# A change to a kernel

A Trainium2 kernel in raw Bass. Each change is traced through the code before it is run; then its result is given, and at the end why.

## The inputs

From the reference program:

~~~python
D_MODEL = 1024
BATCH = 1
SEQ = 512
DEPTH = 2
RMS_EPS = 1e-6
SSD_D_INNER = D_MODEL
SSD_HEAD_DIM = 64
SSD_HEADS = SSD_D_INNER // SSD_HEAD_DIM
SSD_GROUPS = 2
SSD_HEADS_PER_GROUP = SSD_HEADS // SSD_GROUPS
SSD_STATE = 128
SSD_CONV = 4
SSD_CONV_DIM = SSD_D_INNER + 2 * SSD_GROUPS * SSD_STATE
SSD_CHUNK = 128
SSD_NORM_EPS = 1e-5
RET_HEADS = 4
RET_QK_DIM = D_MODEL // 2
RET_V_DIM = D_MODEL
RET_QK_HEAD = RET_QK_DIM // RET_HEADS
RET_V_HEAD = RET_V_DIM // RET_HEADS
RET_CHUNK = 128
ROPE_BASE = 10000.0
IN_WIDTHS = (SSD_D_INNER, SSD_CONV_DIM, SSD_HEADS, RET_QK_DIM, RET_QK_DIM, RET_V_DIM, RET_V_DIM)
IN_PROJ_DIM = SSD_D_INNER + SSD_CONV_DIM + SSD_HEADS + 2 * RET_QK_DIM + 2 * RET_V_DIM
MIX_WIDTH = SSD_D_INNER + RET_V_DIM
RWKV_HEAD = 64
RWKV_HEADS = D_MODEL // RWKV_HEAD
RWKV_DECAY_LORA = 64
RWKV_A_LORA = 64
RWKV_GATE_LORA = 160
RWKV_LN_EPS = 64e-5
MOE_GROUPS = 4
MOE_EXPERTS_PER_GROUP = 4
MOE_EXPERTS = MOE_GROUPS * MOE_EXPERTS_PER_GROUP
~~~

The reference program's inputs, by name, type and shape:

~~~text
x: float32 [1, 512, 1024]
norm_mix_w: float32 [2, 1024]
norm_ffn_w: float32 [2, 1024]
norm_final_w: float32 [1024]
w_in_e: float32 [1, 1024, 5648]
ssd_conv_w: float32 [1, 4, 1536]
ssd_conv_b: float32 [1, 1536]
ssd_dt_bias: float32 [1, 16]
ssd_a_log: float32 [1, 16]
ssd_d: float32 [1, 16]
ssd_norm_w: float32 [1, 1024]
w_out_e: float32 [1, 2048, 1024]
rw_mu: float32 [1, 6, 1024]
rw_wr: float32 [1, 1024, 1024]
rw_wk: float32 [1, 1024, 1024]
rw_wv: float32 [1, 1024, 1024]
rw_wo: float32 [1, 1024, 1024]
rw_w0: float32 [1, 1024]
rw_w1: float32 [1, 1024, 64]
rw_w2: float32 [1, 64, 1024]
rw_a0: float32 [1, 1024]
rw_a1: float32 [1, 1024, 64]
rw_a2: float32 [1, 64, 1024]
rw_g1: float32 [1, 1024, 160]
rw_g2: float32 [1, 160, 1024]
rw_kk: float32 [1, 1024]
rw_ka: float32 [1, 1024]
rw_rk: float32 [1, 16, 64]
rw_lnx_w: float32 [1, 1024]
rw_lnx_b: float32 [1, 1024]
moe_wg: float32 [2, 1024, 4]
moe_bg: float32 [2, 4]
moe_we: float32 [2, 1024, 16]
moe_be: float32 [2, 16]
moe_w1: float32 [2, 16, 1024, 512]
moe_w3: float32 [2, 16, 1024, 512]
moe_w2: float32 [2, 16, 512, 1024]
~~~

## The kernel

This version passes the check below. Parts that the changes do not touch are left out, as marked.

~~~python
from contextlib import ExitStack
import concourse.bass as bass
import numpy as np
from concourse import mybir
ALU = mybir.AluOpType
ACT = mybir.ActivationFunctionType
F32 = mybir.dt.float32
I32 = mybir.dt.int32
U32 = mybir.dt.uint32
AX = mybir.AxisListType
P = 128
SEQ, D = 512, 1024
NT = SEQ // P
KD = D // P
HALF = 512
DEPTH = 2
RMS_EPS = 1e-6
S_HEADS, S_HD, S_GROUPS, S_N, S_CONV = 16, 64, 2, 128, 4
S_HPG = S_HEADS // S_GROUPS
XBC_BLOCKS = (D + 2 * S_GROUPS * S_N) // P
XPAD = SEQ + S_CONV - 1
R_HEADS, R_QK, R_V = 4, 128, 256
MOV = 4
W_HEADS, W_HD, W_LORA, G_LORA = 16, 64, 64, 160
LN_EPS = 64e-5
LOG_DECAY = -float(np.exp(-0.5))
GROUPS, EPG = 4, 4
EXPERTS, FF = GROUPS * EPG, 512
# ... lines 29 to 39 left out
TABLE = MAX_VISITS + 2
ROUTER_ROWS = 32
ROUTED = GROUPS + EXPERTS
# ... lines 43 to 48 stand in the diff
K0 = Q0 + R_HEADS * R_QK
V0 = K0 + R_HEADS * R_QK
G0 = V0 + D
# ... lines 52 to 54 left out
HK = KD // 2
# ... lines 56 to 65 left out
def shape_constants():
    i = np.arange(P)
    f = np.float32
    ident = np.eye(P)
    upto = (i[:, None] <= i[None, :])
    before = (i[:, None] < i[None, :])
    after = (i[:, None] > i[None, :])
# ... lines 73 to 83 left out
    common = np.concatenate([ident, upto, before, after, same_half, half_sel, visit, np.ones((P, P)), fold, slot_of, row_of, iota16, np.tile(head, (P, 1)), more, expert_step, row_half, -2 * visit - 1], 1).astype(f)
# ... lines 85 to 88 left out
    half = R_QK // 2
# ... lines 90 to 95 left out
C_IDENT, C_UPTO, C_BEFORE, C_AFTER, C_SAME = (P * n for n in range(5))
C_HALF = 5 * P
C_VISIT = C_HALF + 2
C_ONES = C_VISIT + TABLE
C_FOLD = C_ONES + P
C_SLOT = C_FOLD + GROUPS + EXPERTS
# ... lines 102 to 116 left out
    def __init__(self, engine, sem):
        self.engine, self.sem, self.n = engine, sem, 0
    def add(self, ins):
        ins.then_inc(self.sem, 1)
        self.n += 1
        return self.n
# ... lines 123 to 127 left out
    def wait(self, n=None):
# ... lines 129 to 132 left out
class Trunk:
    def __init__(self, nc):
        self.nc, self.phase_semaphores = nc, []
    def semaphore(self, name):
        self.phase_semaphores.append(self.nc.alloc_semaphore(name))
        return self.phase_semaphores[-1]
# ... lines 139 to 151 left out
    def load(self, sp):
        for j in range(4):
            sp.dma_start(self.room13[:, 1, 2 * j:2 * j + 2], self.w13[0, j]).then_inc(self.s_w13[j], 16)
        for j in range(2):
            sp.dma_start(self.room2[:, 1, 2 * j:2 * j + 2], self.w2[0, j]).then_inc(self.s_w2[j], 16)
class Norm:
    def __init__(self, t, tag, w_col, xn, ut, ms, banks, used=(None,) * NT, ffn=False):
        self.t, self.w_col, self.xn, self.ut, self.ms, self.banks, self.used = t, w_col, xn, ut, ms, banks, used
        self.s_ms, self.s_root, self.s_inv = (t.semaphore(f"{tag}_{n}") for n in ("ms", "root", "inverse"))
        self.s_part, self.s_copied = (t.semaphore(f"{tag}_{n}") for n in ("partial_logits", "logits_copied")) if ffn else (None, None)
        self.s_xn, self.s_tr, self.s_ev = (t.semaphore(f"{tag}_{n}") for n in ("xn", "transposed", "evacuated"))
    def mean_square(self, dve, m):
        t = self.t
        t.nc.vector.tensor_tensor_reduce(self.xn[:, m, :], t.h[:, m, :], t.h[:, m, :],
                                         1.0 / D, 0.0, ALU.mult, ALU.add, self.ms[:, m:m + 1]).then_inc(self.s_ms, 1)
    def root(self, act, m):
        act.wait_ge(self.s_ms, m + 1)
        self.t.nc.scalar.activation(self.ms[:, m:m + 1], self.ms[:, m:m + 1], ACT.Sqrt, bias=self.t.eps[:, 0:1]).then_inc(self.s_root, 1)
    def squares(self, act, m, ready, count):
        act.wait_ge(ready, count)
        self.t.nc.scalar.activation(self.xn[:, m, :], self.t.h[:, m, :], ACT.Square, accum_out=self.ms[:, m:m + 1]).then_inc(self.s_ms, 1)
    def root_of_sum(self, act, m):
        act.wait_ge(self.s_ms, m + 1)
        self.t.nc.scalar.activation(self.ms[:, m:m + 1], self.ms[:, m:m + 1], ACT.Sqrt, bias=self.t.eps[:, 0:1], scale=1.0 / D).then_inc(self.s_root, 1)
    def inverse(self, dve, m):
        dve.wait_ge(self.s_root, m + 1)
        self.t.nc.vector.reciprocal(self.ms[:, m:m + 1], self.ms[:, m:m + 1]).then_inc(self.s_inv, 1)
    def scale(self, act, m):
        act.wait_ge(self.s_inv, m + 1)
        self.t.nc.scalar.activation(self.xn[:, m, :], self.t.h[:, m, :], ACT.Copy, scale=self.ms[:, m:m + 1]).then_inc(self.s_xn, 1)
    def store(self, sp, layer):
        t = self.t
        for m in range(NT):
            sp.wait_ge(self.s_xn, m + 1)
            sp.dma_start(t.xrows[m * P:(m + 1) * P, :], self.xn[:, m, :]).then_inc(t.s_rows[layer], 16)
# ... lines 187 to 203 left out
    def scale_on_vector(self, dve, m):
        dve.wait_ge(self.s_inv, m + 1)
        self.t.nc.vector.tensor_scalar(self.xn[:, m, :], self.t.h[:, m, :], self.ms[:, m:m + 1], None, ALU.mult).then_inc(self.s_xn, 1)
# ... lines 207 to 214 left out
    def copy_parts(self, act, first, last):
        act.wait_ge(self.s_part, last)
        self.t.nc.scalar.activation(self.t.parts[:, first * P:last * P], self.t.bank[PARTS[first]][:, first * P:last * P], ACT.Copy).then_inc(self.s_copied, 1)
# ... lines 218 to 233 left out
        sem = lambda n: t.semaphore(f"combine{layer}_{n}")
        self.s_row = [sem(f"row{i}") for i in range(2 * NT)]
        self.s_mask, self.s_masked, self.s_spread, self.s_turned, self.s_kept, self.s_part, self.s_add = (
            sem(n) for n in ("mask", "masked", "spread", "turned", "kept", "last_part", "added"))
# ... lines 238 to 245 left out
        self.pos, self.n_all, self.turned, self.y, self.y2 = pos, n_all, turned, y, y2
# ... lines 247 to 250 left out
        slots = lambda blocks: wide(t.common[:, C_SLOT:C_SLOT + 32 * blocks].rearrange("p (s r) -> p s r", s=blocks).unsqueeze(1), P, NT, blocks, 32)
# ... lines 252 to 272 left out
        ch.add(nc.vector.scalar_tensor_tensor(out=self.rel[0], in0=self.gone, scalar=float(FAR), in1=self.pos[:, :, :], op0=ALU.mult, op1=ALU.add))
# ... lines 274 to 322 left out
        for half in range(2):
# ... lines 324 to 328 left out
    def __init__(self, t, c, tag, w_col, xn, ut, layer, rows, w_next):
        self.t, self.w_next = t, w_next.rearrange("(k p) n -> p k n", p=P)
        ms = c.enter_context(t.nc.sbuf_tensor(f"{tag}_ms", [P, NT], F32))
        self.norm = Norm(t, tag, w_col, xn, ut, ms, Combine.PAIRS)
        self.rows = Combine(t, layer, rows)
    def sync(self, sp):
        t = self.t
        sp.wait_ge(self.rows.s_row[2 * NT - 1], 16)
        for half in range(2):
            sp.dma_start(t.ring[half][:, :, :], self.w_next[:, :, half * HALF:(half + 1) * HALF]).then_inc(t.s_wr[half], 16)
# ... lines 339 to 353 left out
    def tensor(self, pe):
        for m in range(NT):
            self.norm.transposes(pe, m)
class FirstNorm:
# ... lines 358 to 361 left out
        ms = c.enter_context(t.nc.sbuf_tensor("mix0_ms", [P, NT], F32))
        self.norm = Norm(t, "mix0", t.col("mix0"), xn, ut, ms, [(2 * m, 2 * m + 1) for m in range(NT)])
        self.root_table = c.enter_context(t.nc.sbuf_tensor("mix0_root_table", [P, 1], F32))
        self.s_eps = t.semaphore("eps_set")
    def sync(self, sp):
# ... lines 367 to 370 left out
        for what in self.LOADS:
# ... lines 372 to 379 left out
            else:
                slot = int(what[1])
                kh, c0 = ((0, 2 * HALF), (1, 2 * HALF), (0, 0), (0, HALF))[slot]
                sp.dma_start(t.ring[slot // 2][:, slot % 2 * HK:(slot % 2 + 1) * HK, :], win[:, kh * HK:(kh + 1) * HK, X0 + c0:X0 + c0 + HALF]
                             ).then_inc(t.s_win[slot], 16)
    def scalar(self, act):
        t, a, norm = self.t, self.a, self.norm
        act.dma_start(t.common[:, :], a["common"]).then_inc(t.s_const, 16)
# ... lines 388 to 393 left out
    def vector(self, dve):
        t, norm = self.t, self.norm
        for i, eps in enumerate((RMS_EPS, 1e-5, LN_EPS)):
            t.nc.vector.memset(t.eps[:, i:i + 1], eps).then_inc(self.s_eps, 1)
        for m in range(NT):
# ... lines 399 to 409 stand in the diff
        for m in range(NT):
            self.norm.transposes(pe, m)
        pe.wait_ge(self.norm.s_ev, 2 * NT)
def in_proj_phase(t, a, xn, ut, s2, s3, s4, parts, xbc, xc, z, g, v, q, k, dt, bt, qr, kr, qt, kt, kd, tmp, a_dt, cum, ecum, ea):
    nc = t.nc
    win = a["w_in_e"][0].rearrange("(k p) n -> p k n", p=P)
    slots = [t.ring[i // 2][:, i % 2 * HK:(i % 2 + 1) * HK, :] for i in range(4)]
    early, late = slice(0, HALF // 2), slice(HALF // 2, SEQ)
    left = {"P1": ut[:, 0:HK, early], "P2": ut[:, HK:KD, early], "P3": s4, "P4": ut[:, HK:KD, late],
            "P5": ut[:, 0:HK, late], "P6": s2, "P7": s3}
    right = {"P1": "11", "P5": "12", "P3": "22", "P2": "21", "P6": "22", "P7": "11", "P4": "21"}
    steps = [("first", 0, None, 0), ("bands", 0, None, 0)] + [("x", 0, None, m) for m in range(NT)]
    for p in range(len(PAIRS)):
        for i, (prod, half) in enumerate((prod, half) for prod in PRODUCTS for half in range(2)):
# ... lines 424 to 434 left out
    made = {s: i + 1 for i, s in enumerate(s for s in steps if s[0] != "cum")}
    copied = {s: i + 1 for i, s in enumerate(s for s in steps if s[0] not in ("first", "cum") and s[2] not in ("P2", "P3", "P7"))}
    summed = {s: i + 1 for i, s in enumerate(("sum", p, c, half) for p in range(len(PAIRS)) for c in ("11", "12", "22") for half in range(2))}
    place = {0: {"11": 2, "12": 3, "22": 0, "21": 1}}
    for p in range(1, len(PAIRS)):
        old = place[p - 1]
        place[p] = {"11": old["12"], "12": old["22"], "22": old["11"], "21": old["21"]}
    loads = [0] * 4
    loaded = {("x", 0): 16, ("x", 1): 16}
# ... lines 444 to 446 left out
        for part in ("11", "12", "22", "21"):
# ... lines 448 to 460 left out
    def banks(p):
        return [(t.bank[6 * (p % 2) + half], t.bank[2 + half], t.bank[4 + half]) for half in range(2)]
    with ExitStack() as c:
        s_parts = t.semaphore("in_dt_parts")
        s_pe = t.semaphore("in_group")
        s_ev = t.semaphore("in_evacuated")
        s_add = t.semaphore("in_sums_added")
        s_left = t.semaphore("in_token_sums")
        s_t = t.semaphore("in_weight_sums")
        s_pad = t.semaphore("in_pad")
        s_dve = t.semaphore("in_dve")
        s_conv = t.semaphore("in_conv")
        s_silu = t.semaphore("in_silu")
# ... lines 474 to 480 left out
        block = c.enter_context(nc.Block())
# ... lines 482 to 484 left out
            def load(p, part):
                i, j = int(part[0]) - 1, int(part[1]) - 1
                kind, c0 = PAIRS[p][j]
                slot = place[p][part]
                sp.dma_start(slots[slot], win[:, i * HK:(i + 1) * HK, FIRST_COL[kind] + c0:FIRST_COL[kind] + c0 + HALF]).then_inc(t.s_win[slot], 16)
# ... lines 490 to 679 left out
                def landed(n):
                    pool.wait_ge(t.s_win[place[p][n]], loaded[(p, n)])
# ... lines 682 to 774 left out
    s4 = src[:, :, :].rearrange("p m (h d) -> p m h d", h=R_HEADS)
# ... lines 776 to 781 left out
        x1, x2, y1, y2 = s4[:, m, :, 0:h], s4[:, m, :, h:], d4[:, m, :, 0:h], d4[:, m, :, h:]
# ... lines 783 to 788 left out
        y1, y2 = d4[:, m, :, 0:h], d4[:, m, :, h:]
# ... lines 790 to 795 left out
        s_tr = t.semaphore("row_transposed")
        block = c.enter_context(nc.Block())
        @block.tensor
        def _(pe):
            for n, (m, b) in enumerate(todo):
                for j in range(4):
                    mm = nc.tensor.transpose(t.bank[n][:, j * P:(j + 1) * P], xc[:, 4 * b + j, m * P:(m + 1) * P], t.ident)
                mm.then_inc(s_tr, 1)
        @block.scalar
        def _(act):
            for n, (m, b) in enumerate(todo):
                if b == 0:
                    act.wait_ge(s_tr, n + 1)
                    nc.scalar.activation(xs[:, m, 0:HALF], t.bank[n][:, :], ACT.Copy)
        @block.vector
        def _(dve):
            for n, (m, b) in enumerate(todo):
                if b:
                    dve.wait_ge(s_tr, n + 1)
                    nc.vector.tensor_copy(xs[:, m, HALF:D], t.bank[n][:, :])
        @block.gpsimd
        def _(pool):
            nc.gpsimd.memset(t.zero[:, :], 0.0)
def retention_phase(t, qt, kt, kd, v, g, s, state, yraw, y, a_dt, mov):
    nc = t.nc
    gamma = [1.0 - 2.0 ** (-5.0 - h) for h in range(R_HEADS)]
    with ExitStack() as c:
# ... lines 823 to 827 left out
        s_raw = t.semaphore("ret_raw")
# ... lines 829 to 832 left out
        ss = c.enter_context(nc.sbuf_tensor("ret_ss", [P, NT, R_HEADS], F32))
        block = c.enter_context(nc.Block())
# ... lines 835 to 866 left out
            def root(act, m):
                act.wait_ge(s_ms, R_HEADS * (m + 1))
                nc.scalar.activation(ss[:, m, :], ss[:, m, :], ACT.Sqrt, bias=t.eps[:, 0:1]).then_inc(s_rt, 1)
# ... lines 870 to 898 left out
        def _(dve):
# ... lines 900 to 906 left out
            def inverse(m):
                dve.wait_ge(s_rt, m + 1)
                nc.vector.reciprocal(ss[:, m, :], ss[:, m, :]).then_inc(s_rs, 1)
            def norm(m):
                dve.wait_ge(s_rs, m + 1)
                for h in range(R_HEADS):
                    hs = slice(h * R_V, (h + 1) * R_V)
                    nc.vector.scalar_tensor_tensor(out=y[:, m, hs], in0=yraw[:, m, hs], scalar=ss[:, m, h:h + 1],
                                                   in1=g[:, m, hs], op0=ALU.mult, op1=ALU.mult)
            for m in range(NT):
# ... lines 917 to 935 left out
                if m:
                    squares(m - 1)
                if m >= 2:
                    inverse(m - 2)
            inverse(NT - 2)
# ... lines 941 to 947 stand in the diff
    nh = NT * S_HEADS
    with ExitStack() as c:
        s_seg = t.semaphore("ssd_segments")
        s_e = t.semaphore("ssd_decays")
        s_cb = t.semaphore("ssd_scores")
        s_cbm = t.semaphore("ssd_scores_masked")
# ... lines 954 to 959 left out
        s_h = t.semaphore("ssd_state")
        s_t = t.semaphore("ssd_y_read")
        s_dve = t.semaphore("ssd_dve")
        s_pool = t.semaphore("ssd_pool")
        s_skip = t.semaphore("ssd_skip")
# ... lines 965 to 975 stand in the diff
                m, gr = steps[u]
                if u >= MOV:
                    pe.wait_ge(s_mov, S_HPG * (u - MOV + 1))
                for i in range(2):
                    if u:
# ... lines 981 to 996 stand in the diff
                    pe.wait_ge(s_t, u - 1)
                for h in range(S_HPG):
                    mm = nc.tensor.matmul(t.bank[5 + u % 2][:, h * S_HD:(h + 1) * S_HD], e[:, u % 2, h, :],
                                          xdt[:, u % 2, h * S_HD:(h + 1) * S_HD], start=True, stop=True)
                if m + 1 < NT:
                    if u:
                        pe.wait_ge(s_h, u)
                    mm = nc.tensor.matmul(t.bank[7][:, :], bt[:, m, gr * P:(gr + 1) * P], xde[:, u % 2, :], start=True, stop=True)
                if m:
                    pe.wait_ge(s_h, u - 1)
# ... lines 1007 to 1012 stand in the diff
                m, gr = steps[u]
                act.wait_ge(s_gate, u + 1)
                nc.scalar.activation(y1[:, u % 2, :], y[:, m, gr * w:(gr + 1) * w], ACT.Square, accum_out=ss[:, u:u + 1]).then_inc(s_ms, 1)
            for u, (m, gr) in enumerate(steps):
                if u >= 2:
                    act.wait_ge(s_y, u - 1)
                for i in range(2):
                    act.wait_ge(s_seg, 2 * u + i + 1)
                    nc.scalar.activation(e[:, u % 2, 4 * i:4 * i + 4, :].rearrange("p h n -> p (h n)"), t.bank[i][:, :], ACT.Exp).then_inc(s_e, 1)
                if u + MOV < len(steps):
                    for h in range(S_HPG):
# ... lines 1024 to 1029 stand in the diff
                squares(act, u)
            act.wait_ge(s_ms, len(steps))
            nc.scalar.activation(ss[:, :], ss[:, :], ACT.Sqrt, bias=t.eps[:, 1:2], scale=1.0 / w).then_inc(s_rs, 1)
            act.wait_ge(s_rs, 2)
# ... lines 1034 to 1040 stand in the diff
            for u, (m, gr) in enumerate(steps):
                c0 = m * S_HEADS + gr * S_HPG
                x = xs[:, m, gr * w:(gr + 1) * w].rearrange("p (h d) -> p h d", h=S_HPG)
                xd = xdt[:, u % 2, :].rearrange("p (h d) -> p h d", h=S_HPG)
# ... lines 1045 to 1051 left out
                if 0 < m < NT - 1:
                    pool.wait_ge(s_h, u - 1)
                    nc.gpsimd.tensor_tensor(decayed[:, gr, :].rearrange("p (h d) -> p h d", h=S_HPG),
                                            state[:, gr, :].rearrange("p (h d) -> p h d", h=S_HPG),
# ... lines 1056 to 1061 stand in the diff
            def tail(u):
                m, gr = steps[u]
                c0 = m * S_HEADS + gr * S_HPG
                gs = slice(gr * w, (gr + 1) * w)
# ... lines 1066 to 1070 left out
                if m + 1 < NT:
                    if m:
                        dve.wait_ge(s_dec, u - 1)
                        nc.vector.tensor_tensor(state[:, gr, :], decayed[:, gr, :], t.bank[7][:, :], ALU.add).then_inc(s_h, 1)
                    else:
                        nc.vector.tensor_copy(state[:, gr, :], t.bank[7][:, :]).then_inc(s_h, 1)
                if m:
# ... lines 1078 to 1081 left out
                    nc.vector.tensor_tensor(yy, yy, t.bank[5 + u % 2][:, :], ALU.add).then_inc(s_t, 1)
                else:
                    nc.vector.tensor_tensor(yy, xs[:, m, gs], t.bank[5 + u % 2][:, :], ALU.add).then_inc(s_t, 1)
                dve.wait_ge(s_t, u + 1)
                nc.vector.tensor_tensor(y[:, m, gs], yy, z[:, m, gs], ALU.mult).then_inc(s_gate, 1)
            for u in range(len(steps)):
# ... lines 1088 to 1094 stand in the diff
                if u:
                    tail(u - 1)
            tail(len(steps) - 1)
            dve.wait_ge(s_rs, 1)
            nc.vector.reciprocal(ss[:, :], ss[:, :]).then_inc(s_rs, 1)
            dve.wait_ge(s_rs, 2)
# ... lines 1101 to 1193 stand in the diff
    chain.link(nc.vector.tensor_tensor(cand, x, wide(mx.unsqueeze(2), *shape), ALU.is_equal))
    chain.link(nc.vector.scalar_tensor_tensor(out=cand, in0=cand, scalar=-32.0, in1=wide(iota.unsqueeze(1), *shape),
                                              op0=ALU.mult, op1=ALU.add))
    chain.link(nc.vector.tensor_reduce(least, cand, AX.X, ALU.min))
    chain.link(nc.vector.tensor_tensor(onehot, cand, wide(least.unsqueeze(2), *shape), ALU.is_equal))
def ffn_norm(t, c, layer, banks, used):
    A = views(t, AT_FFN, [("ut", (KD, SEQ)), ("xn", (NT, D)), ("padded", (NT * ROUTED // EPG * PADDED,)), ("parts", (SEQ,))])
    t.parts = A["parts"]
    t.padded = A["padded"].rearrange("p (m g e) -> p m g e", m=NT, e=PADDED)
    return Norm(t, f"ffn{layer}", t.col(f"ffn{layer}"), A["xn"], A["ut"], t.ffn_ms, banks, used, ffn=True)
def moe(t, a, layer, first, ending):
# ... lines 1205 to 1211 left out
    A = views(t, AT_FFN, [("ut", (KD, SEQ)), ("xn", (NT, D))])
# ... lines 1213 to 1217 left out
    ut, bank = A["ut"], t.bank
# ... lines 1219 to 1221 left out
    with ExitStack() as c:
        sem = lambda n: t.semaphore(f"moe{layer}_{n}")
        s_exp, s_route, s_pick, s_prefix, s_rank = (sem(n) for n in ("exp", "route", "picked", "prefixes", "ranked"))
# ... lines 1225 to 1232 left out
        s_used, s_h, s_silu, s_u = sem("w13_used"), sem("hidden"), sem("silu"), sem("gated")
# ... lines 1234 to 1242 left out
        place = sb("place", [P, NT, lists * EPG])
# ... lines 1244 to 1249 left out
        prod, over = (sb(n, [P, NT, EXPERTS]) for n in ("prod", "over"))
# ... lines 1251 to 1253 left out
        counted = sb("counted", [P, 2, UNIT_LISTS])
# ... lines 1255 to 1273 left out
        after = ending(t, c)
        ending_rows = after.rows
        ending_rows.bind(A["ut"], pos, n_all, views(t, AT_ROWS, [("turned", (4, SEQ))])["turned"], b["y"], b["y2"])
        block = c.enter_context(nc.Block())
        halves = t.xrows.rearrange("r (h n) -> (r h) n", h=2)
        large_rows, small_rows = t.xg[0:REGION, :], t.xg[REGION:REGION + MAX_VISITS * SMALL, :]
        before, ones = t.common[:, C_BEFORE:C_BEFORE + P], t.common[:, C_ONES:C_ONES + P]
# ... lines 1281 to 1747 left out
    low, top = slice(0, W_LORA), slice(W_LORA, P)
# ... lines 1749 to 1753 left out
        sem = lambda n: t.semaphore(f"rw_{n}")
        s_w = [sem(f"weights{i}") for i in range(2)]
        s_lora, s_gate = sem("lora_loaded"), sem("gate_loaded")
        s_scaled, s_tanh = sem("mix_scaled"), sem("tanh")
        s_xj, s_pe, s_ev, s_one, s_dve = sem("mix"), sem("group"), sem("evacuated"), sem("one_minus_mu"), sem("proj_dve")
# ... lines 1759 to 1761 left out
        first = Diagonal(t, "rw", u)
        block = c.enter_context(nc.Block())
# ... lines 1764 to 1862 left out
            def evacuate(i, dst, func, rows=P, bias=0.0):
                act.wait_ge(s_pe, i + 1)
                kw = {} if func is ACT.Copy else {"bias": bias}
                nc.scalar.activation(dst, t.bank[i % BANKS][0:rows, :], func, **kw).then_inc(s_ev, 1)
# ... lines 1867 to 1980 left out
                nc.vector.scalar_tensor_tensor(out=kkn[:, b, :], in0=k[:, b, :], scalar=t.col("kk")[:, b:b + 1], in1=root,
                                               op0=ALU.mult, op1=ALU.mult).then_inc(s_inv, 1)
# ... lines 1983 to 2023 left out
    def __init__(self, t, tag, u):
        self.t, self.u = t, u
        self.s_product, self.s_evacuated = t.semaphore(f"{tag}_diagonal"), t.semaphore(f"{tag}_diagonal_evacuated")
        self.s_step, self.s_solved = t.semaphore(f"{tag}_elimination"), t.semaphore(f"{tag}_solved")
        self.turned, self.solved = (u[n].rearrange("p (c n) -> p c n", c=B32) for n in ("turned", "solved"))
# ... lines 2029 to 2040 left out
    def evacuate(self, act, banks):
        act.wait_ge(self.s_product, 1)
        for rr in range(2):
            self.t.nc.scalar.activation(self.u["diag"][:, rr * HALF:(rr + 1) * HALF], self.t.bank[banks[rr]][:, :], ACT.Copy).then_inc(self.s_evacuated, 1)
# ... lines 2045 to 2054 left out
        part = self.u["diag"][:, 0:n * w].rearrange("p (i c) -> p i c", i=n)
# ... lines 2056 to 2067 left out
            t.semaphore(f"{tag}_{n}") for n in ("norm", "centred", "squares", "var", "root", "bonus_v", "y_done"))
# ... lines 2069 to 2090 left out
    def scale(self, m):
        nc = self.t.nc
        self.dve.wait_ge(self.s_rt, self.begun(m) + 1)
        self.ch.link(nc.vector.reciprocal(self.var[:, m, :], self.var[:, m, :]))
        self.ch.link(nc.vector.tensor_tensor(self.heads(self.y[:, m, :]), self.heads(self.y[:, m, :]), self.per_head(self.var[:, m, :]), ALU.mult))
# ... lines 2096 to 2114 left out
    steps = [(m, p) for m in range(NT) for p in range(2)]
# ... lines 2116 to 2127 left out
    half = lambda rr: slice(64 * rr, 64 * rr + 64)
    quarter = lambda i: slice(B * i, B * i + B)
    with ExitStack() as c:
        sem = lambda n: t.semaphore(f"scan_{n}")
# ... lines 2132 to 2138 left out
        s_up, s_up_e, s_y, s_y_e, s_st = (sem(n) for n in ("update", "update_added", "y", "y_evacuated", "state"))
        block = c.enter_context(nc.Block())
# ... lines 2141 to 2461 left out
    LAST = NT - 1
    with ExitStack() as c:
        sem = lambda n: t.semaphore(f"out_{n}")
        s_tr, s_ev, s_pe, s_add = sem("transposed"), sem("evacuated"), sem("product"), sem("added")
        normed = HeadNorm(t, c, "out", y, v, g, lnw, lnb, sq, keep)
        norm = ffn_norm(t, c, 1, [(2 * (m % 2), 1 + 2 * (m % 2)) for m in range(NT)], (None, None, 0, 1))
        block = c.enter_context(nc.Block())
        @block.sync
        def _(sp):
            sp.wait_ge(normed.s_y, 1)
            first.load(sp)
            norm.store(sp, 1)
        @block.gpsimd
        def _(pool):
            normed.squares(pool, LAST)
# ... lines 2477 to 2516 left out
            def evacuate(m):
                for i in range(2):
                    act.wait_ge(s_tr, 2 * m + i + 1)
                    nc.scalar.activation(mt[:, 4 * i:4 * i + 4, m * P:(m + 1) * P],
                                         t.bank[2 * (m % 2) + i][:, :].rearrange("p (k n) -> p k n", k=4), ACT.Copy).then_inc(s_ev, 1)
# ... lines 2522 to 2573 left out
    low = views(t, RING, [("tt0", (D,)), ("tt1", (D,)), ("t", (HALF,)), ("inv0", (D,)), ("sa", (HALF,))])
    high = views(t, at_kkn, [("diag", (D,)), ("turned", (D,)), ("solved", (D,)), ("inv_t0", (D,))]
                 + [(f"{n}{rr}", (HALF,)) for n in ("ak", "rb", "rk") for rr in range(2)] + [("lt", (8 * 96,))])
# ... lines 2577 to 2599 left out
    def tensor(self, pe):
        pass
# ... lines 2602 to 2647 left out
AT_FFN = 32832
RING = 2 * KD * HALF
def trunk(nc, a, out):
    with ExitStack() as c:
        t = Trunk(nc)
        sb = lambda name, shape, dt=F32: c.enter_context(nc.sbuf_tensor(name, shape, dt))
# ... lines 2654 to 2664 left out
        t.arena = sb("arena", [P, ARENA])
        t.bank = [c.enter_context(nc.psum_tensor(f"bank{i}", [P, HALF], F32)) for i in range(8)]
        t.ident = t.common[:, C_IDENT:C_IDENT + P]
# ... lines 2668 to 2674 stand in the diff
        t.s_layer0 = c.enter_context(nc.semaphore("layer0_loaded"))
        t.s_wr = [c.enter_context(nc.semaphore(f"w_r_loaded{i}")) for i in range(2)]
        t.s_clear = c.enter_context(nc.semaphore("slots_cleared"))
        t.xg, t.xrows = a["xg"], a["xrows"]
        ring = views(t, 0, [("r0", (KD, HALF)), ("r1", (KD, HALF))])
        t.ring = [ring["r0"], ring["r1"]]
        at = RING
        A = views(t, at, [("ut", (KD, SEQ)), ("xbc", (XBC_BLOCKS, XPAD)), ("xc", (XBC_BLOCKS, SEQ)), ("z", (NT, D)), ("g", (NT, D)),
# ... lines 2683 to 2685 left out
        at_ut, at_xbc = at, at + KD * SEQ
# ... lines 2687 to 2694 left out
        low = views(t, at_tmp, [("s2", (HK, SEQ // 2)), ("s3", (HK, SEQ // 2))])
        s4 = t.zero[:, :].rearrange("p (k n) -> p k n", k=HK)
# ... lines 2697 to 2700 left out
        xs = views(t, at_ut, [("xs", (NT, D))])["xs"]
# ... lines 2702 to 2704 left out
        yr = views(t, at_xc, [("yr", (NT, D))])["yr"]
        yraw = views(t, 0, [("yraw", (NT, D))])["yraw"]
        S3 = views(t, at_xbc, [("mov", (MOV, S_HPG * P)), ("y1", (2, HALF)), ("cbm", (2, P))])
        retention_phase(t, qt, kt, R["kd"], A["v"], A["g"], T["s"], T2["state"], yraw, yr, A["a_dt"], S3["mov"])
# ... lines 2709 to 2722 stand in the diff
        moe(t, a, 0, first, lambda t, c: CombinedNorm(t, c, "mix1", t.col("mix1"), xn1, ut1, 0, rows0, a["rw_wr"][0]))
        first = rwkv(t, a)
        F = views(t, 0, [("y", (NT, D)), ("free", (NT, D)), ("rows", (2 * NT, D))])
        moe(t, a, 1, first, lambda t, c: CombinedFinal(t, c, a, out, t.zero, F["rows"], F["y"]))
def kernel(**inputs):
# ... lines 2728 to 2735 left out
    common, layer0 = shape_constants()
# ... lines 2737 to 2767 left out
~~~

## The check

Each version is built for the chip and then run in the instruction-level simulator with its race detector on. The run must end, and the outputs must be finite and agree with the reference within bounds. A version can fail by a data race, a semaphore race, a deadlock, NaN or inf, wrong values, a read of memory that it has not written, or a refusal by the build. The simulator fills memory that was never written with NaN and refuses most reads of bytes that still belong to an earlier tile. The race detector takes semaphore waits and drains, with what follows from them, as order. Queue order serves between TensorE's matmuls and transposes, except in the row-tile case below; on another engine it does not order a compute instruction's write after an earlier compute instruction's read, whatever the distance. It also counts as data races, when nothing orders them, two engines on one PSUM bank and 32-partition quadrant, reads included; two matmuls from different row tiles of one tiling mode into one bank and quadrant; and two Pool instructions in which different Q7 cores both read or both write the same 16 partitions, the cores being counted from each operand's start partition. A wait on an engine's compute instruction covers its earlier compute instructions. Most reads of SBUF or PSUM bytes last written under another tensor's name are refused, padding included.

## Change 1, to the kernel above

~~~diff
--- before.py
+++ after.py
@@ -43,6 +43,7 @@
 PADDED = 3 * EPG - 2
 PARTS, LOGITS = (5, 5, 5, 6), 4
 AT_W13 = 0
+AT_W2_FREE = AT_W13 + 2 * KD * 2 * FF + 2 * FF // P * D - D
 Z0, X0 = 0, D
 DT0 = X0 + XBC_BLOCKS * P
 Q0 = DT0 + S_HEADS
@@ -399,11 +400,11 @@
             dve.wait_ge(t.s_x[m], 16)
             norm.mean_square(dve, m)
             norm.inverse(dve, m)
-            if m == 1:
+            if m == 2:
                 dve.wait_ge(t.s_const, 2 * 16)
-            if m:
-                norm.evacuate(dve, m - 1)
-        norm.evacuate(dve, NT - 1)
+                norm.evacuate(dve, 0)
+        for m in range(1, NT):
+            norm.evacuate(dve, m)
         dve.wait_ge(norm.s_ev, 2 * NT)
     def tensor(self, pe):
         pe.wait_ge(self.t.s_const, 2 * 16)
@@ -941,7 +942,201 @@
             squares(NT - 1)
             inverse(NT - 1)
             norm(NT - 1)
-def ssd_phase(t, xc, xs, bt, z, dt, a_dt, mov, ecum, e, xdt, xde, state, decayed, y1, cbm, y, next_weights):
+class OutProjection:
+    ORDER = [("P1", 0), ("P1", 1), ("P5", 0), ("P5", 1), ("P3", 0), ("P3", 1), ("P2", 0), ("P2", 1), ("P6", 0), ("P6", 1), ("P7", 0), ("P7", 1),
+             ("P4", 0), ("P4", 1)]
+    LAST = ORDER[:10] + [("P7", 0), ("P4", 0), ("P7", 1), ("P4", 1)]
+    SOURCES = 2
+    TURNED = (6, 7)
+    GOES_TO = {"P1": "11", "P5": "22", "P3": "12", "P2": "11", "P6": "12", "P7": "22", "P4": "21"}
+    def __init__(self, t, c, a, y, yr, mt, early_sums, late_sums, first):
+        self.t, self.y, self.yr, self.mt, self.first = t, y, yr, mt, first
+        self.w = a["w_out_e"][0].rearrange("(j k p) n -> j p k n", p=P, k=KD)
+        sem = lambda n: t.semaphore(f"wout_{n}")
+        self.s_yr, self.s_yr_ev, self.s_scaled, self.s_tr, self.s_ev = sem("yr_turned"), sem("yr_kept"), sem("ssd_scaled"), sem("turned"), sem("kept")
+        self.s_pe, self.s_add, self.s_t, self.s_left = sem("product"), sem("added"), sem("weight_sums"), sem("token_sums")
+        self.norm = ffn_norm(t, c, 0, [(2 * (m % 2), 2 * (m % 2) + 1) for m in range(NT)], (None, None, 0, 1))
+        self.slots = [t.ring[i // 2][:, i % 2 * HK:(i % 2 + 1) * HK, :] for i in range(4)]
+        self.made = {(p, prod, half): i + 1 for i, (p, prod, half) in enumerate(
+            (p, prod, half) for p in range(self.SOURCES) for prod, half in (self.ORDER if p == 0 else self.LAST))}
+        self.added = self.made
+        self.place = {0: {"11": 0, "12": 1, "22": 2, "21": 3}}
+        old = self.place[0]
+        self.place[1] = {"11": old["12"], "12": old["22"], "22": old["11"], "21": old["21"]}
+        loads, self.loaded = [0] * 4, {}
+        for p in range(self.SOURCES):
+            for part in ("11", "12", "22", "21"):
+                loads[self.place[p][part]] += 16
+                self.loaded[(p, part)] = loads[self.place[p][part]]
+        early, late = slice(0, HALF // 2), slice(HALF // 2, SEQ)
+        self.left = []
+        for p, (s2, s3, s4) in enumerate((early_sums, late_sums)):
+            low, high = (mt[:, (1 - p) * KD + i * HK:(1 - p) * KD + (i + 1) * HK, :] for i in range(2))
+            self.left.append({"P1": low[:, :, early], "P2": high[:, :, early], "P3": s4, "P4": high[:, :, late], "P5": low[:, :, late], "P6": s2, "P7": s3})
+        self.right = {"P1": "11", "P5": "12", "P3": "22", "P2": "21", "P6": "22", "P7": "11", "P4": "21"}
+    def load(self, sp, p, part):
+        i, j = int(part[0]) - 1, int(part[1]) - 1
+        slot = self.place[p][part]
+        sp.dma_start(self.slots[slot], self.w[1 - p][:, i * HK:(i + 1) * HK, j * HALF:(j + 1) * HALF]).then_inc(self.t.s_wout[slot], 16)
+    def sync(self, sp):
+        for part in ("11", "12", "22", "21"):
+            self.load(sp, 0, part)
+        sp.wait_ge(self.s_pe, self.made[(0, "P5", 1)])
+        sp.wait_ge(self.s_t, 2)
+        self.load(sp, 1, "11")
+        sp.wait_ge(self.s_pe, self.made[(0, "P6", 1)])
+        sp.wait_ge(self.s_t, 4)
+        self.load(sp, 1, "12")
+        sp.wait_ge(self.s_pe, self.made[(0, "P7", 1)])
+        self.load(sp, 1, "22")
+        sp.wait_ge(self.s_pe, self.made[(0, "P4", 1)])
+        self.load(sp, 1, "21")
+        self.first.load(sp)
+        self.norm.store(sp, 0)
+    def turn_retention(self, pe, k):
+        t = self.t
+        if k:
+            pe.wait_ge(self.s_yr_ev, k)
+        for m in range(NT):
+            mm = t.nc.tensor.transpose(t.bank[4][:, m * P:(m + 1) * P], self.yr[:, m, k * P:(k + 1) * P], t.ident)
+        mm.then_inc(self.s_yr, 1)
+    def keep_retention(self, act, k):
+        act.wait_ge(self.s_yr, k + 1)
+        self.t.nc.scalar.activation(self.mt[:, KD + k, :], self.t.bank[4][:, :], ACT.Copy).then_inc(self.s_yr_ev, 1)
+    def banks(self, p, half):
+        return self.t.bank[6 * p + half], self.t.bank[2 + half], self.t.bank[4 + half]
+    def product(self, pe, p, prod, half):
+        t, nc = self.t, self.t.nc
+        a_bank, c_bank, b_bank = self.banks(p, half)
+        bank = {"P5": c_bank, "P3": c_bank, "P2": b_bank}.get(prod, a_bank)
+        begins = prod in ("P1", "P5", "P2")
+        part = self.right[prod]
+        if prod in ("P1", "P3", "P2"):
+            pe.wait_ge(t.s_wout[self.place[p][part]], self.loaded[(p, part)])
+        if prod in ("P5", "P6", "P7", "P4"):
+            pe.wait_ge(self.s_t, 4 * p + {"P5": 1, "P6": 2, "P7": 3, "P4": 4}[prod])
+        if prod in ("P5", "P3"):
+            pe.wait_ge(self.s_left, 4 * p + (2 if prod == "P5" else 4))
+        if p and prod in ("P5", "P2"):
+            pe.wait_ge(self.s_add, self.added[(0, "P3" if prod == "P5" else "P2", half)])
+        if p and prod == "P1":
+            pe.wait_ge(self.s_ev, KD)
+        if prod in ("P3", "P6", "P7", "P4"):
+            pe.wait_ge(self.s_add, self.added[(p, {"P3": "P5", "P6": "P1", "P7": "P6", "P4": "P7"}[prod], half)])
+        u, w = self.left[p][prod], self.slots[self.place[p][part]]
+        for kk in range(HK):
+            mm = nc.tensor.matmul(bank[:, :], u[:, kk, half * P:(half + 1) * P], w[:, kk, :],
+                                  start=begins and kk == 0, stop=kk == HK - 1, skip_group_check=not begins)
+        mm.then_inc(self.s_pe, 1)
+    def tensor(self, pe):
+        t, norm = self.t, self.norm
+        pe.wait_ge(self.s_yr_ev, KD)
+        for i, (prod, half) in enumerate(self.ORDER):
+            self.product(pe, 0, prod, half)
+            if 4 <= i < 4 + KD:
+                n = i - 4
+                if n == 0:
+                    pe.wait_ge(self.s_scaled, NT * S_GROUPS)
+                if n >= 2:
+                    pe.wait_ge(self.s_ev, n - 1)
+                for m in range(NT):
+                    mm = t.nc.tensor.transpose(t.bank[self.TURNED[n % 2]][:, m * P:(m + 1) * P], self.y[:, m, n * P:(n + 1) * P], t.ident)
+                mm.then_inc(self.s_tr, 1)
+        for prod, half in self.LAST:
+            self.product(pe, 1, prod, half)
+            if (prod, half) == ("P7", 0):
+                norm.transposes(pe, 0)
+            if (prod, half) == ("P7", 1):
+                pe.wait_ge(self.s_add, self.added[(1, "P3", 1)])
+                norm.transposes(pe, 1)
+                norm.transposes(pe, 2)
+        norm.partial_logits(pe, 0, 0)
+        norm.partial_logits(pe, 0, 1)
+        norm.unscaled_transposes(pe, NT - 1, self.s_add, len(self.added))
+        norm.partial_logits(pe, 0, 2)
+        norm.partial_logits(pe, 0, 3)
+        norm.fold_logits(pe, 0, NT - 1, 1)
+        norm.fold_logits(pe, NT - 1, NT, 2)
+    def scalar(self, act):
+        t, norm = self.t, self.norm
+        for n in range(KD):
+            act.wait_ge(self.s_tr, n + 1)
+            t.nc.scalar.activation(self.mt[:, n, :], t.bank[self.TURNED[n % 2]][:, :], ACT.Copy, scale=t.col("ssdn")[:, n:n + 1]).then_inc(self.s_ev, 1)
+        for m in range(NT - 1):
+            norm.root(act, m)
+            norm.scale(act, m)
+        norm.squares(act, NT - 1, self.s_add, len(self.added))
+        norm.root_of_sum(act, NT - 1)
+        norm.copy_parts(act, 0, NT - 1)
+        norm.copy_parts(act, NT - 1, NT)
+    def token_sums(self, engine, owner, p):
+        left = self.left[p]
+        early_low, early_high, late_low, late_high = left["P1"], left["P2"], left["P5"], left["P4"]
+        owner.tensor_tensor(left["P7"], early_low, late_low, ALU.subtract).then_inc(self.s_left, 1)
+        engine.wait_ge(self.s_left, 4 * p + 1)
+        owner.tensor_tensor(late_low, late_low, late_high, ALU.add).then_inc(self.s_left, 1)
+        engine.wait_ge(self.s_left, 4 * p + 2)
+        owner.tensor_tensor(left["P6"], late_low, early_low, ALU.subtract).then_inc(self.s_left, 1)
+        engine.wait_ge(self.s_left, 4 * p + 3)
+        owner.tensor_tensor(left["P3"], early_high, left["P6"], ALU.subtract).then_inc(self.s_left, 1)
+    def gpsimd(self, pool):
+        t, nc = self.t, self.t.nc
+        for p in range(self.SOURCES):
+            part = {n: self.slots[slot] for n, slot in self.place[p].items()}
+            def landed(n):
+                pool.wait_ge(t.s_wout[self.place[p][n]], self.loaded[(p, n)])
+            landed("11")
+            landed("12")
+            nc.gpsimd.tensor_tensor(part["12"], part["12"], part["11"], ALU.subtract).then_inc(self.s_t, 1)
+            if p == 0:
+                pool.wait_ge(self.s_yr_ev, KD)
+                self.token_sums(pool, nc.gpsimd, 0)
+            landed("22")
+            pool.wait_ge(self.s_t, 4 * p + 1)
+            pool.wait_ge(self.s_pe, self.made[(p, "P3", 1)])
+            nc.gpsimd.tensor_tensor(part["22"], part["22"], part["12"], ALU.subtract).then_inc(self.s_t, 1)
+            pool.wait_ge(self.s_t, 4 * p + 2)
+            pool.wait_ge(self.s_pe, self.made[(p, "P1", 1)])
+            nc.gpsimd.tensor_tensor(part["11"], part["22"], part["11"], ALU.subtract).then_inc(self.s_t, 1)
+            landed("21")
+            pool.wait_ge(self.s_pe, self.made[(p, "P2", 1)])
+            nc.gpsimd.tensor_tensor(part["21"], part["21"], part["22"], ALU.subtract).then_inc(self.s_t, 1)
+    def add(self, dve, p, prod, half):
+        a_bank, c_bank, b_bank = self.banks(p, half)
+        bank = {"P5": c_bank, "P3": c_bank, "P2": b_bank}.get(prod, a_bank)
+        i, j = (int(n) - 1 for n in self.GOES_TO[prod])
+        dve.wait_ge(self.s_pe, self.made[(p, prod, half)])
+        before = {"P2": (p, "P1", half), "P6": (p, "P3", half), "P7": (p, "P5", half)}.get(prod)
+        if p and before is None:
+            before = (0, {"P1": "P2", "P5": "P7", "P3": "P6", "P4": "P4"}[prod], half)
+        if before is not None:
+            dve.wait_ge(self.s_add, self.added[before])
+        part = self.t.h[:, 2 * i + half, j * HALF:(j + 1) * HALF]
+        self.t.nc.vector.tensor_tensor(part, part, bank[:, :], ALU.add).then_inc(self.s_add, 1)
+    def vector(self, dve):
+        t, norm = self.t, self.norm
+        def squares(m, last):
+            dve.wait_ge(self.s_add, self.added[last])
+            norm.mean_square(dve, m)
+        for prod, half in self.ORDER:
+            self.add(dve, 0, prod, half)
+        dve.wait_ge(self.s_ev, KD)
+        self.token_sums(dve, t.nc.vector, 1)
+        t.nc.vector.memset(t.padded, -3e38)
+        for prod, half in self.LAST:
+            self.add(dve, 1, prod, half)
+            if prod == "P6":
+                squares(half, (1, "P6", half))
+                norm.inverse(dve, half)
+            if (prod, half) == ("P4", 0):
+                squares(2, (1, "P4", 0))
+                norm.inverse(dve, 2)
+                norm.evacuate(dve, 0)
+        for m in range(1, NT):
+            norm.evacuate(dve, m)
+        norm.inverse(dve, NT - 1)
+        norm.scale_on_vector(dve, NT - 1)
+def ssd_phase(t, xc, xs, bt, z, dt, a_dt, mov, ecum, e, xdt, xde, state, decayed, y1, cbm, y, ending):
     nc = t.nc
     steps = [(m, gr) for m in range(NT) for gr in range(S_GROUPS)]
     w = S_HPG * S_HD
@@ -965,11 +1160,11 @@
         s_ms = t.semaphore("ssd_ms")
         s_rs = t.semaphore("ssd_rs")
         ss = c.enter_context(nc.sbuf_tensor("ssd_ss", [P, len(steps)], F32))
+        out = ending(t, c)
         block = c.enter_context(nc.Block())
         @block.sync
         def _(sp):
-            for n in range(2):
-                sp.dma_start(t.ring[n], next_weights[n]).then_inc(t.s_wout[n], 16)
+            out.sync(sp)
         @block.tensor
         def _(pe):
             def front(u):
@@ -981,16 +1176,17 @@
                         pe.wait_ge(s_e, 2 * (u - 1) + i + 1)
                     nc.tensor.matmul(t.bank[i][:, :], t.common[:, C_AFTER:C_AFTER + P], mov[:, u % MOV, i * HALF:(i + 1) * HALF],
                                      start=True, stop=True).then_inc(s_seg, 1)
-                if u >= 2:
-                    pe.wait_ge(s_cbm, u - 1)
+                if u:
+                    pe.wait_ge(s_cbm, u)
                 ms = slice(m * P, (m + 1) * P)
-                nc.tensor.matmul(t.bank[2 + 2 * (u % 2)][:, 0:P], xc[:, KD + gr, ms], xc[:, KD + S_GROUPS + gr, ms],
+                nc.tensor.matmul(t.bank[2][:, 0:P], xc[:, KD + gr, ms], xc[:, KD + S_GROUPS + gr, ms],
                                  start=True, stop=True).then_inc(s_cb, 1)
             front(0)
             for u, (m, gr) in enumerate(steps):
                 ms = slice(m * P, (m + 1) * P)
                 if u + 1 < len(steps):
                     front(u + 1)
+                out.turn_retention(pe, u)
                 pe.wait_ge(s_m, u + 1)
                 pe.wait_ge(s_x, u + 1)
                 if u >= 2:
@@ -1007,6 +1203,10 @@
                     pe.wait_ge(s_t, u)
                     mm = nc.tensor.matmul(t.bank[3][:, :], xc[:, KD + S_GROUPS + gr, ms], state[:, gr, :], start=True, stop=True)
                 mm.then_inc(s_y, 1)
+            pe.wait_ge(s_cbm, len(steps))
+            pe.wait_ge(s_t, len(steps))
+            pe.wait_ge(s_h, len(steps) - S_GROUPS)
+            out.tensor(pe)
         @block.scalar
         def _(act):
             def squares(act, u):
@@ -1024,6 +1224,7 @@
                         col = (u + MOV) * S_HPG + h
                         nc.scalar.activation(mov[:, u % MOV, h * P:(h + 1) * P], t.common[:, C_UPTO:C_UPTO + P], ACT.Copy,
                                              scale=a_dt[:, col:col + 1]).then_inc(s_mov, 1)
+                out.keep_retention(act, u)
                 if u >= 2:
                     squares(act, u - 2)
             for u in range(len(steps) - 2, len(steps)):
@@ -1034,7 +1235,8 @@
             for u, (m, gr) in enumerate(steps):
                 if u % 2:
                     gs = slice(gr * w, (gr + 1) * w)
-                    nc.scalar.activation(y[:, m, gs], y[:, m, gs], ACT.Copy, scale=ss[:, u:u + 1])
+                    nc.scalar.activation(y[:, m, gs], y[:, m, gs], ACT.Copy, scale=ss[:, u:u + 1]).then_inc(out.s_scaled, 1)
+            out.scalar(act)
         @block.gpsimd
         def _(pool):
             ch = Chain(pool, s_pool)
@@ -1056,6 +1258,8 @@
                                             wide(ecum[:, nh + c0:nh + c0 + S_HPG].unsqueeze(2), P, S_HPG, S_HD), ALU.mult).then_inc(s_dec, 1)
                 nc.gpsimd.tensor_tensor(x, x, wide(t.row("dskip")[:, gr * S_HPG:(gr + 1) * S_HPG].unsqueeze(2), P, S_HPG, S_HD),
                                         ALU.mult).then_inc(s_skip, 1)
+            pool.wait_ge(s_seg, 2 * len(steps))
+            out.gpsimd(pool)
         @block.vector
         def _(dve):
             ch = Chain(dve, s_dve)
@@ -1088,7 +1292,7 @@
                 dve.wait_ge(s_cb, u + 1)
                 if u >= 2:
                     dve.wait_ge(s_m, u - 1)
-                nc.vector.tensor_tensor(cbm[:, u % 2, :], t.bank[2 + 2 * (u % 2)][:, 0:P], t.common[:, C_UPTO:C_UPTO + P], ALU.mult).then_inc(s_cbm, 1)
+                nc.vector.tensor_tensor(cbm[:, u % 2, :], t.bank[2][:, 0:P], t.common[:, C_UPTO:C_UPTO + P], ALU.mult).then_inc(s_cbm, 1)
                 dve.wait_ge(s_cbm, u + 1)
                 dve.wait_ge(s_e, 2 * (u + 1))
                 nc.vector.tensor_tensor(e[:, u % 2], e[:, u % 2], wide(cbm[:, u % 2, :].unsqueeze(1), P, S_HPG, P), ALU.mult).then_inc(s_m, 1)
@@ -1101,93 +1305,8 @@
             for u, (m, gr) in enumerate(steps):
                 if u % 2 == 0:
                     gs = slice(gr * w, (gr + 1) * w)
-                    nc.vector.tensor_scalar(y[:, m, gs], y[:, m, gs], ss[:, u:u + 1], None, ALU.mult)
-def proj_phase(t, tag, srcs, scales, mt, chunks, ring, w_sem, ffn_layer, first):
-    nc = t.nc
-    n_half = len(srcs)
-    with ExitStack() as c:
-        s_tr = t.semaphore(f"{tag}_transposed")
-        s_ev = t.semaphore(f"{tag}_evacuated")
-        s_pe = t.semaphore(f"{tag}_group")
-        s_add = t.semaphore(f"{tag}_added")
-        s_use = t.semaphore(f"{tag}_chunk_used")
-        norm = ffn_norm(t, c, ffn_layer, [(2 * (m % 2), 2 * (m % 2) + 1) for m in range(NT)], (None, None, 0, 1))
-        block = c.enter_context(nc.Block())
-        banks = n_half * KD
-        @block.sync
-        def _(sp):
-            for n in range(2, len(chunks)):
-                half, part = divmod(n - 2, n_half)
-                if part == n_half - 1:
-                    sp.wait_ge(s_pe, NT * (half + 1))
-                else:
-                    sp.wait_ge(s_use, half + 1)
-                sp.dma_start(ring[n % 2], chunks[n]).then_inc(w_sem[n % 2], 16)
-            sp.wait_ge(s_pe, 2 * NT - 1)
-            first.load(sp)
-            norm.store(sp, ffn_layer)
-        @block.tensor
-        def _(pe):
-            for n in range(banks):
-                if n >= 8:
-                    pe.wait_ge(s_ev, n - 7)
-                for m in range(NT):
-                    mm = nc.tensor.transpose(t.bank[n % 8][:, m * P:(m + 1) * P], srcs[n // KD][:, m, (n % KD) * P:(n % KD + 1) * P], t.ident)
-                mm.then_inc(s_tr, 1)
-            pe.wait_ge(s_ev, banks)
-            for n in range(len(chunks)):
-                half, part = divmod(n, n_half)
-                pe.wait_ge(w_sem[n % 2], 16 * (n // 2 + 1))
-                for m in range(NT):
-                    for kk in range(KD):
-                        mm = nc.tensor.matmul(t.bank[4 * half + m][:, :], mt[:, part * KD + kk, m * P:(m + 1) * P],
-                                              ring[n % 2][:, kk, :], start=part == 0 and kk == 0,
-                                              stop=part == n_half - 1 and kk == KD - 1)
-                    if part == n_half - 1:
-                        mm.then_inc(s_pe, 1)
-                    elif m == NT - 1:
-                        mm.then_inc(s_use, 1)
-                    if n == len(chunks) - 1 and m:
-                        norm.transposes(pe, m - 1)
-            norm.partial_logits(pe, ffn_layer, 0)
-            norm.partial_logits(pe, ffn_layer, 1)
-            norm.unscaled_transposes(pe, NT - 1, s_add, 2 * NT)
-            norm.partial_logits(pe, ffn_layer, 2)
-            norm.partial_logits(pe, ffn_layer, 3)
-            norm.fold_logits(pe, 0, NT - 1, 1)
-            norm.fold_logits(pe, NT - 1, NT, 2)
-        @block.scalar
-        def _(act):
-            for n in range(0, banks):
-                act.wait_ge(s_tr, n + 1)
-                sc = scales[n // KD]
-                nc.scalar.activation(mt[:, n, :], t.bank[n % 8][:, :], ACT.Copy,
-                                     scale=1.0 if sc is None else sc[:, n % KD:n % KD + 1]).then_inc(s_ev, 1)
-            for m in range(NT - 1):
-                norm.root(act, m)
-                norm.scale(act, m)
-            norm.squares(act, NT - 1, s_add, 2 * NT)
-            norm.root_of_sum(act, NT - 1)
-            norm.copy_parts(act, 0, NT - 1)
-            norm.copy_parts(act, NT - 1, NT)
-        @block.vector
-        def _(dve):
-            nc.vector.memset(t.padded, -3e38)
-            for half in range(2):
-                for m in range(NT):
-                    dve.wait_ge(s_pe, NT * half + m + 1)
-                    hs = t.h[:, m, half * HALF:(half + 1) * HALF]
-                    nc.vector.tensor_tensor(hs, hs, t.bank[4 * half + m][:, :], ALU.add).then_inc(s_add, 1)
-                    if half and m < NT - 1:
-                        dve.wait_ge(s_add, NT + m + 1)
-                        norm.mean_square(dve, m)
-                        norm.inverse(dve, m)
-                        if m:
-                            norm.evacuate(dve, m - 1)
-            for m in range(NT - 2, NT):
-                norm.evacuate(dve, m)
-            norm.inverse(dve, NT - 1)
-            norm.scale_on_vector(dve, NT - 1)
+                    nc.vector.tensor_scalar(y[:, m, gs], y[:, m, gs], ss[:, u:u + 1], None, ALU.mult).then_inc(out.s_scaled, 1)
+            out.vector(dve)
 def first_max(nc, chain, onehot, x, mx, least, cand, iota):
     shape = [P, NT, x.shape[2]]
     chain.link(nc.vector.tensor_reduce(mx, x, AX.X, ALU.max))
@@ -2668,7 +2787,7 @@
         t.col = lambda n: t.cols[:, COLS[n][0]:COLS[n][0] + COLS[n][1]]
         t.row = lambda n: t.rows[:, ROWS[n][0]:ROWS[n][0] + ROWS[n][1]]
         t.s_win = [c.enter_context(nc.semaphore(f"w_in_loaded{i}")) for i in range(4)]
-        t.s_wout = [c.enter_context(nc.semaphore(f"w_out_loaded{i}")) for i in range(2)]
+        t.s_wout = [c.enter_context(nc.semaphore(f"w_out_loaded{i}")) for i in range(4)]
         t.s_rows = [c.enter_context(nc.semaphore(f"rows_stored{i}")) for i in range(DEPTH)]
         t.s_x = [c.enter_context(nc.semaphore(f"x_loaded{m}")) for m in range(NT)]
         t.s_const, t.s_more = c.enter_context(nc.semaphore("constants_loaded")), c.enter_context(nc.semaphore("more_constants_loaded"))
@@ -2709,14 +2828,16 @@
         S1 = views(t, at_q, [("e", (2, S_HPG, P)), ("xdt", (2, HALF)), ("xde", (2, HALF))])
         S2 = views(t, at_tmp, [("state", (S_GROUPS, HALF)), ("decayed", (S_GROUPS, HALF))])
         ys = A["v"]
-        w = a["w_out_e"][0].rearrange("(j k p) n -> j p k n", p=P, k=KD)
-        w_out = [w[j][:, :, n * HALF:(n + 1) * HALF] for n in range(2) for j in range(2)]
-        ssd_phase(t, A["xc"], xs, A["bt"], A["z"], A["dt"], A["a_dt"], S3["mov"], A["ecum"], S1["e"], S1["xdt"], S1["xde"],
-                  S2["state"], S2["decayed"], S3["y1"], S3["cbm"], ys, w_out)
         mt = views(t, at_z, [("mt", (2 * KD, SEQ))])["mt"]
+        token = (HK, SEQ // 2)
+        O1 = views(t, at_xbc, [("s2", token), ("s3", token), ("s4", token)])
+        O2 = views(t, AT_FFN + 2 * KD * SEQ + NT * ROUTED // EPG * PADDED + SEQ, [("s2", token), ("s3", token)])
+        O3 = views(t, AT_W2_FREE, [("s4", token)])
         t.recycle_semaphores()
         first = FirstExpert(t, a, 0)
-        proj_phase(t, "wout", [ys, yr], [t.col("ssdn"), None], mt, w_out, t.ring, t.s_wout, 0, first)
+        out_projection = lambda t, c: OutProjection(t, c, a, ys, yr, mt, (O1["s2"], O1["s3"], O1["s4"]), (O2["s2"], O2["s3"], O3["s4"]), first)
+        ssd_phase(t, A["xc"], xs, A["bt"], A["z"], A["dt"], A["a_dt"], S3["mov"], A["ecum"], S1["e"], S1["xdt"], S1["xde"],
+                  S2["state"], S2["decayed"], S3["y1"], S3["cbm"], ys, out_projection)
         xn1 = views(t, RING + 7 * KD * SEQ, [("xn", (NT, D))])["xn"]
         ut1 = views(t, RING, [("ut", (KD, SEQ))])["ut"]
         rows0 = views(t, RING, [("rows", (2 * NT, D))])["rows"]
~~~

### Trace

**1. The hunks, in order.**
- Constants: new `AT_W2_FREE = AT_W13 + 2*KD*2*FF + 2*FF//P*D - D`.
- `FirstNorm.vector`: evacuation 0 moves to m == 2, evacuations 1 and 2 move after the loop.
- New `OutProjection`: semaphores `wout_*`; four ring slots with `s_wout[0..3]`; banks 0..7; token sums in O1, O2, O3, and one per source in place in `mt`; weight sums in the ring.
- `ssd_phase`: takes `ending`; SP, PE, ACT, Pool and DVE each call into it. The score matmul uses bank 2 only. `turn_retention` uses bank 4. `s_scaled` is added.
- `proj_phase` is removed.
- `trunk`: four `s_wout`, new views O1, O2, O3; `recycle_semaphores` and `FirstExpert` move before `ssd_phase`.

**2. FirstNorm.** Could the later evacuation stall PE? Its banks are `(2*m, 2*m+1)`, a distinct pair for each m, so no transpose needs an earlier evacuation for a bank. DVE still waits `s_const` before evacuation 0. ACT needs `s_ms` and `s_inv`, which DVE supplies without waiting on PE until m == 2. PE's transposes of block 0 need only `s_const` and xn 0. No cycle shows.

**3. Bank 2 for every score.** `front(u+1)` waits `s_cbm >= u+1`, the DVE read of step u. DVE's cbm(u) follows tail(u-2), which needs PE's main part of u-2. PE issues that before `front(u)`. At u=0, `front(1)` waits for cbm(0), which needs only `s_cb` 1. At u=7 there is no further front. This closes.

**4. Bank 4 for the retention turn.** `turn_retention(u)` waits `s_yr_ev >= u`. ACT's `keep_retention(u)` waits `s_yr >= u+1` and follows Exp(u), whose `s_seg` comes from `front(u)`. `front(u+1)` waits for Exp(u), which precedes keep(u). No cycle. The output goes to `mt[:, KD+k]`. With `at_z`, mt's second half is g's region, since the printed view order has z then g, each 4096 floats; g is used by retention, an earlier phase.

**5. Handing banks to the projection.** PE waits `s_cbm` 8 (bank 2), `s_t` 8 (banks 3, 5, 6) and `s_h` 6 (bank 7: six steps have m+1 < NT). Are banks 0 and 1 covered against ACT's Exp? `s_yr_ev >= 8` stands after ACT's last Exp, so the wait covers it; it covers bank 4 too.

**6. Arithmetic.** The token sums are S3 = A11-A21, S1 = A21+A22, S2 = S1-A11, S4 = A12-S2. The weight sums are T1 = B12-B11, T2 = B22-T1, then T2-B11 = B22-B12, then B21-T2. Bank a holds P1, P1+P6, then +P7, then +P4. Bank c holds P5, then P5+P3. The additions give 11: P1+P2; 12: (P5+P3)+(P1+P6); 22: P5+(P1+P6+P7); 21: the whole. That is the Winograd form with the sign folded into T4. Values are right if nothing overwrites an operand.

**7. Ring slots.** place[1] is 11→1, 12→2, 22→0, 21→3. Slot 1 reloads after P5 (`s_pe` 4) and `s_t` 2, its last readers. Slot 2 reloads after P6 and `s_t` 4. Slot 0 reloads after P7, slot 3 after P4. Each `s_wout` value goes 16 then 32. Pool writes T2 after P3, T3 after P1, T4 after P2. All are ordered.

**8. O1.** `at_xbc` with three blocks of 1024 floats overlaps mov slots 0..2. `pool.wait_ge(s_seg, 2*len(steps))` means all 16 mov readers are complete before Pool writes.

**9. What does SP do after the last ring load?** After `sp.wait_ge(self.s_pe, self.made[(0, "P4", 1)])`, that is 14, come `self.load(sp, 1, "21")` and then `self.first.load(sp)`, with no further wait. So the expert weights are written while source p=1 is still ahead. The removed code waited `s_pe >= 2*NT - 1`, almost the end of the projection. Which bytes does this touch?

`room13[:, 1, 2j:2j+2]`, j in 0..3, has eight blocks in slot 1; `room2[:, 1, 2j:2j+2]`, j in 0..1, has four. The new constant's own terms give the sizes: `2*KD*2*FF` = 16384 floats for w13's two slots, and `2*FF//P*D` = 8192 for w2's two. From AT_W13 = 0, w2 is 16384..24576 and slot 1 is 20480..24576. The definition of `room2` is in left-out lines; this reading rests on that constant and the indices used.

`AT_W2_FREE` = 16384 + 8192 - 1024 = 23552. O3's s4 is HK*256 = 1024 floats, 23552..24576. That is block 3 of w2's slot 1, which `first.load` fills with j = 1.

**10. Is that write ordered with s4's users?** s4 of p=1 is `left[1]["P3"]`. DVE writes it in `token_sums(dve, ..., 1)`, after the additions of ORDER, the last of which waits `s_pe >= 14`. PE reads it in (1, "P3", 0) and (1, "P3", 1), at `s_pe` 19 and 20. The DMA starts from the same `s_pe >= 14` and signals only `s_w2[1]`, on which neither DVE nor PE waits in the printed code. SP waits neither `s_left >= 8` nor made[(1, "P3", 1)]. The Trainium skill's DMA engines page says a DMA's order comes from its completion semaphore and the issuer's wait; here no such link exists. The DMA write, the DVE write and the PE reads are therefore unordered on every schedule.

**11. The other DMA targets.** w13's slot 1 (8192..16384) covers xs and O1; O1's readers P3, P6, P7 of p=0 end by 14. w2's slot 1 also covers part of yr, already turned. mt begins at 24612 by the printed sizes, above 24576. Only s4 of p=1 is live there.

**12. Tail of the projection.** For p=1 bank a is 6/7, guarded by `s_ev >= KD`. Transposes 0 into banks 0, 1 follow xn 0, whose chain starts after the (1, P6, 0) add. Transposes 1 wait for the (1, P3, 1) add on banks 2, 3. Transposes 2 need evacuation 0, which DVE runs after (P4, 0), already issued by PE. No deadlock.

**13. Weighing.** Waits, banks and algebra otherwise close. The unordered overlap in steps 9 and 10 does not depend on timing, and the race detector should report it before any value is compared. Wrong values would be only the later consequence. The remaining doubt is the unprinted layout of `room2`. The forecast is a data race between the expert-weight DMA and the token sum s4.

Verdict before the run: it fails with a data race (chance of passing: 12 in 100).

### Result

The version failed with a data race.

~~~text
RaceCondition: Single-core race (core 0)
WRITE(arena) without proper synchronization with prior op WRITE(arena) that updates moe0_w2_loaded1 to 16, but this WRITE only waited on moe0_w2_loaded1 >= 0 since its last clear or decrement (20 increments before that are not counted). The prior op is SDMA packets on HWDGE queue of SP (qSPDynamicHW) engines 0,1,2,3,4,5,6,7,8,9,10,11,12,13,14,15 (#62 on engine 0).
Prior Instruction I-1675 :  SP DMACopy out=[dt.float32@arena_set+22528:[[44800, 128], [1, 2048]]] in=[dt.float32@in_moe_w2_set+262144:[[2048, 128], [1, 2048]]] queue=qSPDynamicHW mode=Copy oob_is_err=True cce_op=AluOpType.bypass single_packet=False ant_dge_precooked=True  update:S[moe0_w2_loaded1]+=16
Current Instruction I-2589 : DVE TensorTensor wait:S[wout_token_sums]>=7 out=[dt.float32@arena_set+23552:[[44800, 128], [1, 1024]]] in=[dt.float32@arena_set+26660:[[44800, 128], [512, 4], [1, 256]], dt.float32@arena_set+41736:[[44800, 128], [1, 1024]]] op=AluOpType.subtract  update:S[wout_token_sums]++1
~~~

## Trying a fix

Steps 9 and 10 found this fault. The prior DMACopy, which raises `moe0_w2_loaded1`, writes 22528..24576. The current DVE TensorTensor, after `wout_token_sums` 7, writes O3's s4 at 23552. SP must wait for s4's last reader, product (1, "P3", 1), before `first.load`.

~~~diff
--- before.py
+++ after.py
@@ -992,4 +992,5 @@
         sp.wait_ge(self.s_pe, self.made[(0, "P4", 1)])
         self.load(sp, 1, "21")
+        sp.wait_ge(self.s_pe, self.made[(1, "P3", 1)])
         self.first.load(sp)
         self.norm.store(sp, 0)
~~~

`made[(1, "P3", 1)]` is 20. PE issues that product only after `s_left` reaches 8, so one wait orders the DVE write and both PE reads before the load. The product needs the ring loads that SP has already issued, never the expert weights, so no cycle arises. The other targets were dead at 14. What remains is a second fault hidden behind the first, in left-out norm or expert code; the printed waits make that less likely than a pass. Chance of passing: 83 in 100.

The patched version passed the check.

The run confirms the cure in the simulator; the patched version was not run on a chip. The DMA write now follows the last read of s4, and the change keeps its shape. Given up is the overlap of the whole `first.load` with P1, P5 and P3 of source 1. That is wider than needed: only the j = 1 load of `room2` meets s4, so a wait before that load alone, handed to `FirstExpert.load` by this caller, should serve; that form was not run.

## Why change 1 failed

The deciding rule, from the Trainium skill's page "DMA: Bandwidth & Descriptors", is that only a wait on the full completion count shows that a DMA has landed. DVE and PE have no such wait, and SP issued the load without waiting for the users of s4. Before the change no s4 lay there, and SP waited `s_pe >= 2*NT - 1`.

A chip could be harmed (not run): a late sum spoils an expert weight block, and a DMA landing between the sum and P3's last read can spoil P3's operand.

The trace in hindsight. The forecast was right, by the right cause. Steps 9 and 10 decided it. Only the last sentence of step 10 is too wide: PE's (1, P3) waits `s_left` >= 8, so DVE's write and PE's reads are ordered with each other, and it is the DMA write that is unordered with both. Step 9 rested on the unprinted layout of `room2`; the message's offset 22528 for blocks 2 and 3 settles it, placing slot 1 at 20480. Offset 26660 likewise confirms mt at 24612. Step 2 relied on left-out lines of `FirstNorm.scalar` and `transposes`, and step 12 on those of the norm's transposes; the patched version keeps both places and passes. The trace named no second fault, and none showed.

To carry over. When scratch is placed inside a buffer that a prefetch fills, compute both byte ranges and check that the prefetch's start waits for the scratch's last reader or that the ranges are disjoint, especially where a change moves the prefetch earlier.
